# A change to a kernel

A Trainium2 kernel in Tile. Each change is traced through the code before it is run; then its result is given, and at the end why.

## The inputs

From the reference program:

~~~python
D_MODEL = 1024
BATCH = 1
SEQ = 256
DEPTH = 2
HEAD_DIM = 64
BLOCK = 128
ROPE_THETA = 10000.0
EPS = 1e-6
A_HEADS = 8
IDX_HEADS = 4
IDX_DIM = 64
TOPK_MAX = 256
B_Q_HEADS = 8
B_KV_HEADS = 2
WINDOW = 128
C_HEADS = 8
A_WIDTH = A_HEADS * HEAD_DIM
B_WIDTH = B_Q_HEADS * HEAD_DIM
B_KV_WIDTH = B_KV_HEADS * HEAD_DIM
C_WIDTH = C_HEADS * HEAD_DIM
SPLIT_SIZES = (
    A_WIDTH, A_WIDTH, A_WIDTH, A_WIDTH,
    IDX_HEADS * IDX_DIM, IDX_DIM, IDX_HEADS,
    B_WIDTH, B_KV_WIDTH, B_KV_WIDTH, B_WIDTH,
    C_WIDTH, C_WIDTH, C_WIDTH, C_WIDTH,
    D_MODEL, D_MODEL, D_MODEL,
)
D_IN = int(sum(SPLIT_SIZES))
SPLIT_OFFSETS = [int(o) for o in np.cumsum(SPLIT_SIZES)[:-1]]
CTX_LEN = 256
GRID_W = 64
N_MIXERS = 4
GROUP_W = D_MODEL // N_MIXERS
D_MIX = GROUP_W * N_MIXERS
HG_DK = 64
HG_DV = 64
HG_HEADS = GROUP_W // HG_DV
HG_CHUNK = 64
GA_HEADS = GROUP_W // HEAD_DIM
GA_KV = GA_HEADS // 2
DF_V = 64
DF_QK = DF_V // 2
DF_HEADS = GROUP_W // DF_V
WN_KV = WN_HEADS // 2
def setup_inputs(seed=0):
    out = dict(first_inputs(seed))
    for name, value in second_inputs(seed + 1).items():
        if name != "x":
            out[name + "_2"] = value
    return out
def setup_inputs(seed=0):
    import zlib
    import numpy as np
    out = dict(_drawn_inputs(seed))
    spreads = {}
    factors = {'norm_g': 8.0,
     'b_ada': 7.13,
     'sinks': 8.0,
     'w_br_a': 3.265,
     'w_br_b': 3.764,
     'final_g': 2.832,
     'ctx_2': 4.631,
     'b_ada_2': 8.0,
     'hg_lb_logits_2': 8.0,
     'hg_norm_g_2': 45.002,
     'ga_q_norm_g_2': 8.0,
     'ga_k_norm_g_2': 22.012,
     'df_lambda_2': 8.0,
     'df_subln_g_2': 64.0,
     'wn_sink_2': 64.0}
    for name, (base, spread) in spreads.items():
        noise = np.random.default_rng([zlib.crc32(name.encode()), seed]).standard_normal(out[name].shape)
        drawn = base * np.exp(spread * noise) if base else spread * noise
        out[name] = __import__('jax').numpy.asarray(drawn.astype(out[name].dtype))
    for name, factor in factors.items():
        out[name] = (out[name] * factor).astype(out[name].dtype)
    return out
~~~

## The kernel

This version passes the check below. Parts that the changes do not touch are left out, as marked.

~~~python
import math
from collections import deque
from contextlib import ExitStack
import concourse.bass as bass
import concourse.tile as tile
from concourse import mybir
F32 = mybir.dt.float32
F32R = mybir.dt.float32r
BF = mybir.dt.bfloat16
U8 = mybir.dt.uint8
AF = mybir.ActivationFunctionType
OP = mybir.AluOpType
AX = mybir.AxisListType
NEG = -1.0e30
FILL = -3.0e38
TAKEN = -3.3e38
TAKEN_TH = -3.2e38
EPS = 1e-6
LN_EPS = 1e-5
ALPHA = 4.0 ** 0.25
OFF1 = dict(aq=0, ak=512, av=1024, ag=1536, idx=2048, bq=2372, bkv=2884, bg=3140,
            cq=3652, ck=4164, cv=4676, cg=5188, ma=5700, mb=6724, mc=7748)
def _ap(t, base, dims):
    return bass.AP(tensor=t.tensor, offset=base.offset,
                   ap=[[base.ap[0][0], base.ap[0][1]]] + [list(d) for d in dims])
def _flat(t):
    n = len(t.shape)
    ax = "abcd"[:n - 1]
    return t.rearrange("p " + " ".join(ax) + " -> p (" + " ".join(ax) + ")")
_CF = (("cfill", (128,)), ("ctri", (128,)), ("cs64", (2, 2, 64)),
       ("cs32", (2, 2, 32)), ("dmask", (4,)))
_COLS = 188
_CB = (("identb", (128,), BF), ("bandm", (3, 128), BF), ("gmask", (5, 32), U8), ("gmask32", (128,), U8),
       ("gmask64", (128,), U8))
class Halves:
    def __init__(self, ts):
        self.ts = ts
    def __getitem__(self, i):
        _, k = i[:2]
        if isinstance(k, int):
            return self.ts[k // 4][(i[0], k % 4) + tuple(i[2:])]
        h = k.start // 4
        return self.ts[h][(i[0], slice(k.start - 4 * h, k.stop - 4 * h)) + tuple(i[2:])]
    def parts(self):
        return [(t, slice(4 * h, 4 * h + 4)) for h, t in enumerate(self.ts)]
def _parts(t):
    return t.parts() if isinstance(t, Halves) else [(t, slice(0, 8))]
class Net:
    BUFS = {"th": 3, "pe": 3, "ro": 3, "rstd": 1, "score": 1, "adas": 1, "cs": 1, "rc": 1, "g1": 1, "g2": 1, "g4": 1}
    def __init__(self, ctx, tc, I, out, dbg=None):
        self.tc, self.nc, self.I, self.out = tc, tc.nc, I, out
        self.dbg = dbg or (lambda *a: None)
        pool = lambda name, bufs, **k: ctx.enter_context(tc.tile_pool(name=name, bufs=bufs, **k))
        self.const = pool("const", 1)
        self.keep = pool("keep", 1)
        self.wr = pool("wr", 3)
        self.wh = pool("wh", 4)
        self.wl = pool("wl", 4)
        self.wk = pool("wk", 2)
        self.dram = pool("dram", 1, space=bass.MemoryType.DRAM)
        ps = bass.MemoryType.PSUM
        self.pj = pool("pj", 3, space=ps)
        self.lg = pool("lg", 2, space=ps)
        self.tr = pool("tr", 2, space=ps)
        self.py = pool("py", 1, space=ps)
        self.bg = deque()
        self.due = self.rate = 0.0
        self.spare = None
        self.nspare = 0
    def K(self, name, shape, dt=F32, tag=None):
        return self.keep.tile(shape, dt, name=name, tag=tag or name)
    def W(self, name, shape, dt=F32, tag=None):
        tag = tag or name
        return self.wk.tile(shape, dt, name=name, tag=tag, bufs=self.BUFS.get(tag))
    def P(self, pool, shape, dt=F32):
        return pool.tile(shape, dt, name="ps")
    def halves(self, name):
        return Halves([self.K(name + t, [128, 4, 256], tag=t) for t in ("t3a", "t3b")])
    def pair(self, name, tags):
        return tuple(self.K(name + s, [128, 8, 256], F32R, tag=t) for s, t in zip("hl", tags))
    def mm(self, o, l, r, start=True, stop=True):
        self.nc.tensor.matmul(o, l, r, start=start, stop=stop, skip_group_check=True)
    def T(self, o, i):
        n = i.shape[0]
        self.nc.tensor.transpose(o, i, self.ident[:n, :n])
    def split(self, h, l, x, eng="s"):
        if eng == "s":
            self.nc.scalar.activation(h, x, AF.Copy)
        else:
            self.nc.vector.tensor_copy(h, x)
        self.nc.vector.tensor_tensor(l, x, h, op=OP.subtract)
    def load_consts(self):
        nc, I, C = self.nc, self.I, self.const
        cols = C.tile([128, _COLS], F32, name="cols")
        nc.sync.dma_start(out=cols, in_=I["cols"])
        self.colB, self.colA = cols[:, 24:120], cols[:, 120:188]
        self.sel4 = C.tile([128, 128], F32, name="sel4")
        self.ones = C.tile([128, 128], F32, name="ones")
        self.mhalf = C.tile([128, 8], F32, name="mhalf")
        self.cs = C.tile([128, 8, 32], F32, name="cs")
        nc.vector.memset(self.cs, 0.0)
        th = self.W("cth", [128, 24], tag="af")
# ... lines 103 to 112 left out
    def load_cs1(self):
        cs1 = self.const.tile([128, 2, 2, 64], F32, name="cs1")
        self.nc.sync.dma_start(out=cs1, in_=self.I["cs1"])
        self.cs1 = cs1
    def more_consts(self):
        nc, I, C, V = self.nc, self.I, self.const, self.nc.vector
        cf = C.tile([128, sum(math.prod(n) for _, n in _CF)], F32, name="cf")
# ... lines 120 to 122 left out
        rows = C.tile([128, 280], F32, name="rows")
# ... lines 124 to 129 left out
        for name, shape in _CF:
# ... lines 131 to 137 left out
        for name, shape, dt in _CB:
            n = math.prod(shape)
            t = C.tile([128, n], dt, name="c_" + name)
# ... lines 141 to 145 left out
        self.nones = C.tile([128, 128], F32, name="nones")
        V.memset(self.nones, -1.0)
        self.nsink1 = C.tile([128, 16], F32, name="nsink1")
        V.tensor_scalar(self.nsink1, self.sink1, -1.0, None, op0=OP.mult)
        self.nsink2 = C.tile([128, 8], F32, name="nsink2")
# ... lines 151 to 154 left out
        sm = C.tile([128, 4], F32, name="lamsm")
        V.tensor_reduce(sm, pr, axis=AX.X, op=OP.add)
        nc.scalar.activation(sm, sm, AF.Exp)
        self.nlam = C.tile([128, 2], F32, name="nlam")
# ... lines 159 to 165 left out
        m = C.tile([128, 4], F32, name="lbm")
        V.tensor_tensor(m, lb[:, 0], lb[:, 1], op=OP.max)
        e = C.tile([128, 2, 4], F32, name="lbe")
# ... lines 169 to 173 left out
        lbs = C.tile([128, 2, 4], F32, name="lbs")
# ... lines 175 to 177 left out
        self.fB = C.tile([128, 2, 4], F32, name="fB")
        self.fA = C.tile([128, 2, 4], F32, name="fA")
        V.tensor_scalar(self.fB, lbs, -0.5, 0.5, op0=OP.mult, op1=OP.add)
        V.tensor_tensor(self.fA, self.fB, lbs, op=OP.add)
    def raw(self, ap, k0, c0, n, spare=False):
        if spare and self.spare:
            w = self.K("wsp", [128, 4, 256], tag=self.spare[self.nspare % len(self.spare)])
            self.nspare += 1
        else:
            w = self.wr.tile([128, 4, 256], F32, name="wr", tag="wr")
        self.nc.sync.dma_start(out=w[:, :, :n], in_=ap[k0 * 128:k0 * 128 + 512, c0:c0 + n].rearrange(
            "(k p) n -> p k n", p=128))
        return w
    def wtile(self, ap, c0, n=256, kt=8, pre=None):
        hs, ls = [], []
        for k in range(0, kt, 4):
            r = pre[k // 4] if pre else self.raw(ap, k, c0, n)
            h = self.wh.tile([128, 4, 256], F32R, name="wh", tag="wh")
            l = self.wl.tile([128, 4, 256], F32R, name="wl", tag="wl")
            self.split(h[:, :, :n], l[:, :, :n], r[:, :, :n])
            hs.append(h)
            ls.append(l)
        return tuple(lambda k, c=slice(0, n), t=t: t[k // 4][:, k % 4, c] for t in (hs, ls))
    def after_tile(self):
        self.due += self.rate
        while self.due >= 1 and self.bg:
            self.due -= 1
            self.bg.popleft()()
    def fill(self, n, tags):
        keep, self.spare = self.spare, tags
        for _ in range(min(n, len(self.bg))):
            self.bg.popleft()()
        self.spare = keep
    def proj_tok(self, w, n, u):
        p = self.P(self.pj, [128, 2, 256])
        for t in range(2):
            ts = slice(t * 128, t * 128 + 128)
            for k in range(8):
                for i, (a, b) in enumerate(((0, 0), (1, 0), (0, 1))):
                    self.mm(p[:, t, :n], u[a][:, k, ts], w[b](k), start=k == 0 and i == 0,
                            stop=k == 7 and i == 2)
        return p
    def proj_ch(self, w, u, kt=8):
        p = self.P(self.pj, [128, 2, 256])
        for j in range(2):
            cs = slice(j * 128, j * 128 + 128)
            for k in range(kt):
                for i, (a, b) in enumerate(((0, 0), (1, 0), (0, 1))):
                    self.mm(p[:, j, :], w[b](k, cs), u[a][:, k, :], start=k == 0 and i == 0,
                            stop=k == kt - 1 and i == 2)
        return p
    def ada(self, l, blk):
# ... lines 230 to 233 left out
        mod = self.const.tile([128, 24, nv], F32, name=f"mod{blk}{l}")
        def load(n):
            return [self.raw(wa, k, n * 256, 256, True) for k in (0, 4)]
# ... lines 237 to 253 left out
        return mod, [lambda ws=None, n=n: job(n, ws) for n in range(12)], load
    def chan_sum(self, x, square=False):
        p = self.P(self.lg, [128, 512])
        for k in range(8):
            if square and k % 2 == 0:
                q = self.W("th", [128, 2, 256])
                self.nc.scalar.activation(q, x[:, k:k + 2], AF.Square)
            g = 32 * (k % 4)
            self.mm(p[g:g + 32, :256], self.ones[:, :32], q[:, k % 2] if square else x[:, k], start=k < 4, stop=k >= 4)
        sb = self.W("cs", [128, 256])
        self.nc.scalar.activation(sb, p[:, :256], AF.Copy)
        return sb
    def mean_row(self, x):
        sb = self.chan_sum(x)
        p = self.P(self.lg, [128, 512])
        self.mm(p[:, :256], self.sel4, sb)
        return p[:, :256]
    def rstd_row(self, x, eps):
        V = self.nc.vector
# ... lines 273 to 286 left out
    def log_exp(self, ins):
        with self.tc.issue_after(ins.ins):
            p = self.nc.scalar.preload_act_table_set("natural_log_exp_and_others")
        return self.tc.issue_after(p.ins)
    def rstd_small(self, r, ss):
        self.nc.vector.tensor_scalar(r, ss, 1.0 / 64, EPS, op0=OP.mult, op1=OP.add)
        self.nc.gpsimd.tensor_tensor(r, r, self.mhalf[:, :r.shape[1]], op=OP.pow)
    def rope(self, dst, src, H, cs, D=64, axial=False, dup=False):
        V = self.nc.vector
        n = H * D
        src = src[:, :, :n]
# ... lines 298 to 320 left out
        else:
            V.tensor_tensor(dst, t1, b, op=OP.add)
    def tok_to_ch(self, dst, src, scale=1.0, n=2):
        p = self.P(self.tr, [128, 2, 2, 128])
        for j in range(n):
            for t in range(2):
                self.T(p[:, j, t], src[:, t, 128 * j:128 * j + 128])
        self.nc.scalar.activation(dst, p[:, :n].rearrange("p j t n -> p j (t n)"), AF.Copy, scale=scale)
    def probs(self, hs, L, logits, nm, ss, nsink=None):
        nc = self.nc
        nh = len(hs)
        p = self.P(self.lg, [128, nh, L])
        logits(p)
        sl = slice(hs[0], hs[-1] + 1, hs[1] - hs[0] if nh > 1 else 1)
        nmx = nm[:, sl]
        nc.vector.tensor_reduce(nmx, p, axis=AX.X, op=OP.max, negate=True)
        if nsink is not None:
            nc.vector.tensor_tensor(nmx, nmx, nsink[:, sl], op=OP.min)
        e = self.W("pe", [128, nh, L])
        for j, h in enumerate(hs):
            nc.scalar.activation(e[:, j, :], p[:, j, :], AF.Exp, bias=nm[:, h:h + 1], accum_out=ss[:, h:h + 1])
        return e
    def p_times_v(self, e, hs, L, y, v):
        nst = L // 128
        p = self.P(self.tr, [128, 4, 128])
        ef = e.rearrange("p h (s c) -> p (h s) c", c=128)
        nb = ef.shape[1]
        for b in range(nb):
            self.T(p[:, b, :], ef[:, b, :])
        pt = self.W("pt", [128, 4, 128])
        self.nc.scalar.activation(pt[:, :nb], p[:, :nb], AF.Copy)
        for j, h in enumerate(hs):
            for s in range(nst):
                self.mm(y[:, h, :], pt[:, j * nst + s, :], v(h, s), start=s == 0, stop=s == nst - 1)
    def softmax_scale(self, nm, ss, H, sink=None):
        nc = self.nc
        if sink is not None:
            es = self.W("es", [128, 8])[:, :H]
            nc.vector.tensor_tensor(es, nm, sink, op=OP.add)
            nc.scalar.activation(es, es, AF.Exp)
            nc.vector.tensor_tensor(ss, ss, es, op=OP.add)
        r = self.W("rec", [128, 8])[:, :H]
        nc.vector.reciprocal(r, ss)
        return r
    def y_scale(self, y, r, H, tag=None):
        ysb = self.K("ys", [128, H, 64], tag=tag) if tag else self.W("ysb", [128, H, 64])
        self.nc.vector.tensor_tensor(ysb, y, r[:, :, None].to_broadcast([128, H, 64]), op=OP.mult)
        return ysb
    def stat(self, name):
        return self.W(name, [128, 8])
    def gate_silu(self, dst, p):
        nc = self.nc
        th = self.W("th", [128, 2, 256])
        nc.scalar.activation(th, p, AF.Tanh, scale=0.5)
        nc.vector.scalar_tensor_tensor(dst, th, 1.0, p, op0=OP.add, op1=OP.mult)
    def affine_split(self, h, l, x, scale, bias, r=None):
        V = self.nc.vector
        for k in range(8):
            t = self.W("af", [128, 256])
            if r is None:
                V.tensor_scalar(t, x[:, k], scale[:, k:k + 1], None, op0=OP.mult)
            else:
                V.scalar_tensor_tensor(t, x[:, k], scale[:, k:k + 1], r, op0=OP.mult, op1=OP.mult)
            self.nc.scalar.activation(h[:, k], t, AF.Identity, bias=bias[:, k:k + 1])
            V.scalar_tensor_tensor(l[:, k], t, bias[:, k:k + 1], h[:, k], op0=OP.add, op1=OP.subtract)
    def block1(self, l, xT, mod, pre):
        nc, V, A = self.nc, self.nc.vector, self.nc.scalar
        wi = self.I["w_in"][l]
        r = self.rstd_row(xT, EPS)
        g1 = self.W("g1", [128, 8])
# ... lines 391 to 395 left out
        if l == 1:
            self.fill(4, ["a4", "a5", "a6", "g1", "g2", "g3", "t3a", "t3b"])
        def tiles(nm, n):
            for i in range(n):
                yield i, self.wtile(wi, OFF1[nm] + 256 * i)
                self.after_tile()
# ... lines 402 to 405 left out
        ro = self.W("ro", [128, 2, 4, 64])
# ... lines 407 to 413 left out
        ro = self.W("ro", [128, 2, 4, 64])
# ... lines 415 to 417 left out
        for t in range(2):
            L = 128 * (t + 1)
            S = self.W("score", [128, 256])[:, :L]
# ... lines 421 to 441 left out
        for nm, dst, sc in (("aq", aqT, 0.125), ("ak", akT, 1.0)):
# ... lines 443 to 451 left out
        gT = {m: self.K("g" + m, [128, 4, 256], tag=t) for m, t in (("a", "g1"), ("b", "g2"), ("c", "g3"))}
        Y = {m: tuple(self.K("y" + m + s, [128, 4, 256], F32R, tag=t) for s, t in zip("hl", tg))
             for m, tg in (("a", ("a1", "a2")), ("c", ("a4", "a5")), ("b", ("a7", "a3")))}
        def gate(m):
            for i, w in tiles(m + "g", 2):
                self.gate_silu(gT[m][:, 2 * i:2 * i + 2], self.proj_ch(w, u))
# ... lines 458 to 461 left out
        for nm, dst, sc in (("cq", cqT, 0.125), ("ck", ckT, 1.0)):
# ... lines 463 to 489 left out
        acc = self.K("mga", [128, 8, 256], tag="at")
        for mi, m in enumerate("acb"):
            thm = self.K("thm", [128, 8, 256], tag=("t1", "t2")[mi % 2])
            for i, w in tiles("m" + m, 4):
# ... lines 494 to 496 left out
            for n in range(4):
                cs = slice(2 * n, 2 * n + 2)
                p = self.proj_ch(self.wtile(self.I["w_br_" + m][l], 256 * n, kt=4), Y[m], kt=4)
                t = acc[:, cs] if m == "a" else self.W("th", [128, 2, 256])
                V.scalar_tensor_tensor(t, thm[:, cs], 1.0, p, op0=OP.add, op1=OP.mult)
                if m != "a":
                    V.tensor_tensor(acc[:, cs], acc[:, cs], t, op=OP.add)
                if m == "b":
                    self.split(mg[0][:, cs], mg[1][:, cs], acc[:, cs])
                if n % 2:
                    self.after_tile()
        g4 = self.W("g4", [128, 8])
        V.tensor_scalar(g4, mod[:, 16:24, 0], 0.25, None, op0=OP.mult)
        for n in range(4):
            w = self.wtile(self.I["w_out"][l], 256 * n)
            p = self.proj_ch(w, mg)
            for j in range(2):
                k = 2 * n + j
                V.scalar_tensor_tensor(xT[:, k], p[:, j], g4[:, k:k + 1], xT[:, k], op0=OP.mult, op1=OP.add)
            self.after_tile()
        self.dbg(f"x{l}", xT)
    def finish1(self, ys, gT, Y):
        for t in range(2):
            p = self.P(self.tr, [128, 4, 128])
            src = ys[t].rearrange("p h d -> p (h d)")
            for j in range(4):
                self.T(p[:, j, :], src[:, 128 * j:128 * j + 128])
            ts = slice(t * 128, t * 128 + 128)
            y = self.W("th", [128, 4, 128])
            self.nc.vector.tensor_tensor(y, p, gT[:, :, ts], op=OP.mult)
            self.split(Y[0][:, :, ts], Y[1][:, :, ts], y)
    def causal_softmax(self, H, tags, qT, kT, v, mask, sink=None, nsink=None):
        ys = []
        for t in range(2):
            L = 128 * (t + 1)
            nh = 512 // L
            nm, ss = self.stat("nm"), self.stat("ss")
            y = self.P(self.py, [128, H, 64])
            m = mask(t)
            for g in range(H // nh):
                h0 = g % 2 + 2 * nh * (g // 2)
                hs = list(range(h0, h0 + 2 * nh, 2))
                def logits(p):
                    for j, h in enumerate(hs):
                        b = 64 * (h % 2)
                        self.mm(p[:, j, :], qT[b:b + 64, h // 2, t * 128:t * 128 + 128], kT(h)[:, :L],
                                start=j == 0, stop=False)
                    self.mm(p, self.identb, m[:, None, :L].to_broadcast([128, nh, L]), start=False, stop=True)
                e = self.probs(hs, L, logits, nm, ss, nsink)
                self.p_times_v(e, hs, L, y, v)
            r = self.softmax_scale(nm, ss, H, sink)
            ys.append(self.y_scale(y, r, H, tags[t]))
        return ys
    def stick(self, qT, kT, v, g, Y):
        nc, V, A = self.nc, self.nc.vector, self.nc.scalar
        sl = [(slice(None), slice(None), slice(128 * s, 256)) for s in range(2)]
        for q in range(2):
            es = self.K("ste", [128, 4, 2, 256], tag="at")
            for a in range(2):
                b = 64 * a
                ps = []
                x = self.K("stx", [128, 768], tag=("s3", "n2")[a])
                xs = [x[:, :512].rearrange("p (j t) -> p j t", j=2), x[:, 512:].rearrange("p (j t) -> p j t", j=2)]
                for s in range(2):
                    p = self.P(self.lg, [128, 2, 256])
                    for j in range(2):
                        c = 2 * q + j
                        self.mm(p[:, j, 128 * s:], kT[b:b + 64, c, s * 128:s * 128 + 128],
                                qT[b:b + 64, c, 128 * s:], start=j == 0, stop=False)
                    self.mm(p[:, :, 128 * s:128 * s + 128], self.identb,
                            self.bandm[:, 0:1].to_broadcast([128, 2, 128]), start=False, stop=True)
                    ps.append(p)
                    ins = A.activation(xs[s], p[sl[s]], AF.Abs)
                with self.log_exp(ins):
                    A.activation(x, x, AF.Exp, scale=-1.0)
                    A.activation(x, x, AF.Ln, bias=1.0)
                for s in range(2):
                    V.scalar_tensor_tensor(xs[s], ps[s][sl[s]], 0.0, xs[s], op0=OP.max, op1=OP.add)
                for s in range(2):
                    self.mm(ps[s][sl[s]], self.ctri, xs[s], start=False, stop=True)
                    if s == 0:
                        self.mm(ps[0][sl[1]], self.nones, xs[1], start=False, stop=True)
                    A.activation(es[:, 2 * a + s][sl[s]], ps[s][sl[s]], AF.Exp)
            y = self.P(self.py, [128, 2, 256])
            for j in range(2):
                for s in range(2):
                    for a in range(2):
                        h = 2 * (2 * q + j) + a
                        self.mm(y[64 * a:64 * a + 64, j, 128 * s:], v[:, s, 64 * h:64 * h + 64],
                                es[:, 2 * a + s, j, 128 * s:], start=s == 0, stop=s == 1)
            yt = self.W("th", [128, 2, 256])
            V.tensor_tensor(yt, y, g[:, 2 * q:2 * q + 2], op=OP.mult)
            self.split(Y[0][:, 2 * q:2 * q + 2], Y[1][:, 2 * q:2 * q + 2], yt)
    def mod_cols(self, g, b, mod, v):
        V = self.nc.vector
# ... lines 592 to 603 left out
    def residual(self, n, r, g, b, name):
        V = self.nc.vector
# ... lines 606 to 618 left out
        d = self.dram.tile([128, 8, 256], F32, name=name)
# ... lines 620 to 622 left out
    def norm_layer(self, x):
        V = self.nc.vector
        s = self.mean_row(x)
        for k in range(0, 8, 2):
            V.scalar_tensor_tensor(x[:, k:k + 2], s[:, None, :].to_broadcast([128, 2, 256]), -1.0 / 1024,
                                   x[:, k:k + 2], op0=OP.mult, op1=OP.add)
        return self.rstd_row(x, LN_EPS)
    def forget(self, l, d, p, FT, KT):
        V = self.nc.vector
        th = self.W("th", [128, 2, 256])
        self.nc.scalar.activation(th, p, AF.Tanh, scale=0.5)
        for c in range(2):
            i = 2 * d + c
            V.tensor_scalar(FT[:, 1 - d, c], th[:, c], self.fB[:, l, i:i + 1], self.fA[:, l, i:i + 1],
                            op0=OP.mult, op1=OP.add)
        V.tensor_scalar(KT[:, d], FT[:, 1 - d], -0.5, 0.5, op0=OP.mult, op1=OP.add)
    def gla(self, FT, KT, QT, out, state, S0, v, atag, ytag):
        nc, V, A = self.nc, self.nc.vector, self.nc.scalar
        if out:
# ... lines 642 to 645 left out
        def rhs(h, t0, w, b):
            a = QT[64 * (h % 2):64 * (h % 2) + 64, 0, h // 2, t0:t0 + 1]
            return _ap(QT, a, [[2 * b, w // (2 * b)], [512 + b, 2], [1, b]])
        def small(lhs, rh, first, mask):
            for a in range(2):
# ... lines 651 to 659 left out
                else:
                    V.copy_predicated(cmp_[:, a].rearrange("p c t n -> p (c t) n"),
                                      mask[:, None, :].to_broadcast([128, 4, 32]),
                                      p.rearrange("p c t n -> p (c t) n"))
        def diag_view(a, base, st):
            return _ap(att, att[:, 0, a, 0, base:base + 1], [[256, 2], [st, 2], [1, 128]])
        if out:
# ... lines 667 to 712 left out
        if state:
# ... lines 714 to 727 left out
            for a in range(2):
                r = slice(64 * a, 64 * a + 64)
                A.activation(ns[r, :, r], p[r, :, r], AF.Copy)
        if not out:
            return None, ns
        y = self.P(self.py, [128, 2, 4, 64])
        for t in range(2):
            first = True
            if S0 is not None:
                for d in range(2):
                    for ct in range(2):
                        self.mm(y[:, t, 2 * ct:2 * ct + 2], QT[:, 1 - d, ct, 128 * t:128 * t + 128],
                                S0[:, 2 * d + ct], start=first, stop=False)
                        first = False
            for h in range(4):
                for s in range(2):
                    self.mm(y[:, t, h], att[:, s, h % 2, h // 2, 128 * t:128 * t + 128],
                            v(s, h // 2)[:, 64 * (h % 2):64 * (h % 2) + 64], start=first, stop=h == 3 and s == 1)
                    first = False
        y = y.rearrange("p t h d -> p (t h) d")
        ss = self.sumsq(y)
        r = self.W("rec", [128, 8])
        self.rstd_small(r, ss)
        return self.y_scale(y, r, 8, ytag), ns
    def sumsq(self, y):
        sq = self.W("th", [128, 8, 64])
        self.nc.scalar.activation(sq, y, AF.Square)
        ss = self.W("ssq", [128, 8])
        self.nc.vector.tensor_reduce(ss, sq, axis=AX.X, op=OP.add)
        return ss
    def gqa(self, qT, kT, k0, L, v, ytag, masks=None, sink=None, nsink=None):
        nh = 512 // L
        nm, ss = self.stat("nm"), self.stat("ss")
        y = self.P(self.py, [128, 8, 64])
        for t in range(2):
            ts = slice(4 * t, 4 * t + 4)
            for g in range(4 // nh):
                hs = [g] if nh == 1 else [g, g + 2]
                def logits(p):
                    for j, h in enumerate(hs):
                        b = 64 * (h % 2)
                        self.mm(p[:, j, :], qT[b:b + 64, h // 2, t * 128:t * 128 + 128],
                                kT[b:b + 64, h // 2, k0:k0 + L], start=j == 0, stop=masks is None)
                    if masks is not None:
                        m, st = masks[t]
                        self.mm(p[:, :, 128 * st:128 * st + 128], self.identb, m, start=False, stop=True)
                e = self.probs(hs, L, logits, nm[:, ts], ss[:, ts], nsink)
                self.p_times_v(e, hs, L, y[:, ts], v)
        if sink is not None:
            for t in range(2):
                ts = slice(4 * t, 4 * t + 4)
                es = self.W("es", [128, 8])[:, :4]
                self.nc.vector.tensor_tensor(es, nm[:, ts], sink, op=OP.add)
                self.nc.scalar.activation(es, es, AF.Exp)
                self.nc.vector.tensor_tensor(ss[:, ts], ss[:, ts], es, op=OP.add)
        return self.y_scale(y, self.softmax_scale(nm, ss, 8), 8, ytag)
    def diff(self, l, qT, kT, k0, L, v, ytag):
        V = self.nc.vector
        y = self.P(self.py, [128, 8, 64])
        r = self.W("rec", [128, 8])
        for t in range(2):
            nm, ss = self.stat("nm"), self.stat("ss")
            for h in range(4):
                qz = self.W("qz", [128, 2, 128])
                ct = h // 2
                mo = 2 * (h % 2)
                V.tensor_tensor(qz, qT[:, ct:ct + 1, t * 128:t * 128 + 128].to_broadcast([128, 2, 128]),
                                self.dmask[:, mo:mo + 2, None].to_broadcast([128, 2, 128]), op=OP.mult)
                es = []
                for ms in ([[0], [1]] if L == 512 else [[0, 1]]):
                    def logits(p):
                        for j, m in enumerate(ms):
                            self.mm(p[:, j, :], qz[:, m], kT[:, ct, k0:k0 + L])
                    e = self.probs([2 * h + m for m in ms], L, logits, nm, ss)
                    es += [e[:, j, :] for j in range(len(ms))]
                c = self.W("dc", [128, 1])
                V.reciprocal(c, ss[:, 2 * h + 1:2 * h + 2])
                V.scalar_tensor_tensor(c, ss[:, 2 * h:2 * h + 1], self.nlam[:, l:l + 1], c, op0=OP.mult, op1=OP.mult)
                V.scalar_tensor_tensor(es[0], es[1], c, es[0], op0=OP.mult, op1=OP.add)
                self.p_times_v(es[0][:, None, :], [0], L, y[:, 4 * t + h:4 * t + h + 1], lambda _, s, h=h: v(h, s))
            V.reciprocal(r[:, 4 * t:4 * t + 4], ss[:, 0:8:2])
        sq = self.sumsq(y)
        V.tensor_tensor(sq, sq, r, op=OP.mult)
        V.tensor_tensor(sq, sq, r, op=OP.mult)
        self.rstd_small(sq, sq)
        V.tensor_tensor(r, r, sq, op=OP.mult)
        return self.y_scale(y, r, 8, ytag)
    def finish2(self, ys, g, gain=None):
        V = self.nc.vector
        p = self.P(self.tr, [128, 2, 2, 128])
        src = ys.rearrange("p (t h) d -> p t (h d)", t=2)
        for j in range(2):
            for t in range(2):
                self.T(p[:, j, t], src[:, t, 128 * j:128 * j + 128])
        p = p.rearrange("p j t n -> p j (t n)")
        if gain is None:
            V.tensor_tensor(g, p, g, op=OP.mult)
        else:
            V.scalar_tensor_tensor(g, p, gain, g, op0=OP.mult, op1=OP.mult)
    def qk_gain(self, l):
        V = self.nc.vector
        out = []
        for g in (self.gq, self.gk):
# ... lines 831 to 833 left out
            for tt in range(2):
                V.tensor_tensor(t[:, tt, 0], self.cs64[:, tt, 0], gl, op=OP.mult)
                V.tensor_tensor(t[:, tt, 1].rearrange("p (b a d) -> p b a d", b=2, a=2),
                                self.cs64[:, tt, 1].rearrange("p (b a d) -> p b a d", b=2, a=2), gs, op=OP.mult)
            out.append(t)
        return out
    def block2(self, l, R, H, mod, context_done):
        nc, V, A = self.nc, self.nc.vector, self.nc.scalar
        wi = self.I["w_in_2"][l]
        st = ("c", "x")
        qs = st if l == 0 else ("x",)
        si = {"x": 0, "c": 1}
        key = {s: slice(256 * si[s], 256 * si[s] + 256) for s in st}
# ... lines 847 to 849 left out
        G, ys, FT, KT, QT, ai, S0 = {}, {}, {}, {}, {}, {}, {}
# ... lines 851 to 854 left out
        def streams(w, ss, act):
            for s in ss:
                act(s, w)
            self.after_tile()
        def gate(m):
            streams(self.wtile(wi, 2816 + 256 * m), qs, lambda s, w: self.gate_silu(
                G[s][:, 2 * m:2 * m + 2], self.proj_ch(w, H[s])))
# ... lines 862 to 874 left out
        def scan(s):
            ys["A", s], S0[s] = self.gla(FT[s], KT[s], QT[s], s in qs, s == "c", S0["c"] if s == "x" else None,
                                         lambda tt, c: ai[s][:, tt, 128 * c:128 * c + 128], tag["at" + s], tag["A" + s])
# ... lines 878 to 890 left out
        def q_b(s, w):
            xn = normed(self.proj_tok(w, 256, H[s]), 4)
            ro = self.W("ro", [128, 2, 4, 64])
            if s == "x":
                self.rope(ro, xn, 4, csq, axial=True)
            else:
                V.tensor_tensor(ro, xn.rearrange("p t (h d) -> p t h d", d=64),
                                self.gq[:, None, None, 64 * l:64 * l + 64].to_broadcast([128, 2, 4, 64]), op=OP.mult)
            self.tok_to_ch(qB[:, si[s]], f2(ro), 0.125)
        def kv_b(s, w):
            p = self.proj_tok(w, 256, H[s])
            A.activation(vB[:, 2 * si[s]:2 * si[s] + 2], p[:, :, 128:], AF.Copy)
            xn = normed(p, 2)
            ro = self.W("ro", [128, 2, 4, 64])
            rk = ro.rearrange("p t (k a) d -> p t k a d", a=2)
            if s == "x":
                self.rope(rk, xn, 2, csk, axial=True, dup=True)
            else:
                for t in range(2):
                    V.tensor_tensor(rk[:, t], xn[:, t].rearrange("p (k d) -> p k d", k=2)[:, :, None]
                                    .to_broadcast([128, 2, 2, 64]),
                                    self.gk[:, None, None, 64 * l:64 * l + 64].to_broadcast([128, 2, 2, 64]), op=OP.mult)
            self.tok_to_ch(kB[:, :, key[s]], f2(ro))
        def mixer_b(s):
            k0, L = k0L[s]
            vo = 2 * si[s]
            ys["B", s] = self.gqa(qB[:, si[s]], kB, k0, L,
                                  lambda h, q: vB[:, vo + q, 64 * (h // 2):64 * (h // 2) + 64], tag["B" + s])
        def qk_c(s, w, dst):
            p = self.proj_tok(w, 256, H[s])
            ro = self.W("ro", [128, 2, 4, 64])
            if s == "x":
                self.rope(f2(ro).rearrange("p t (h d) -> p t h d", d=32), p, 8, self.cs32, D=32, axial=True)
            else:
                A.activation(f2(ro), p, AF.Copy)
            self.tok_to_ch(dst, f2(ro))
        def mixer_c(s):
            k0, L = k0L[s]
            vo = 2 * si[s]
            ys["C", s] = self.diff(l, qC[:, si[s]], kC, k0, L, lambda h, q: vC[:, vo + q, 64 * h:64 * h + 64],
                                   tag["C" + s])
        def q_d(s, w):
            p = self.proj_tok(w, 256, H[s])
            ro = self.W("ro", [128, 2, 4, 64])
            if s == "x":
                self.rope(ro, p, 4, self.cs64, axial=True)
            else:
                A.activation(f2(ro), p, AF.Copy)
            self.tok_to_ch(qD[:, si[s]], f2(ro), 0.125)
        def kv_d(s, w):
            p = self.proj_tok(w, 256, H[s])
            A.activation(vD[:, 2 * si[s]:2 * si[s] + 2], p[:, :, 128:], AF.Copy)
            ro = self.W("ro", [128, 2, 4, 64])
            rk = ro.rearrange("p t (k a) d -> p t k a d", a=2)
            if s == "x":
                self.rope(rk, p, 2, self.cs64, axial=True, dup=True)
            else:
                for t in range(2):
                    A.activation(rk[:, t], p[:, t, :128].rearrange("p (k d) -> p k d", k=2)[:, :, None]
                                 .to_broadcast([128, 2, 2, 64]), AF.Copy)
            self.tok_to_ch(kD[:, :, key[s]], f2(ro))
        def mixer_d(s):
            k0, L = k0L[s]
            vo = 2 * si[s]
            ys["D", s] = self.gqa(qD[:, si[s]], kD, k0, L,
                                  lambda h, q: vD[:, vo + q, 64 * (h // 2):64 * (h // 2) + 64], tag["D" + s],
                                  masks=[(self.bandm[:, 1], 1), (self.bandm[:, 2], 0)] if s == "x" else None,
                                  sink=self.sink2[:, 4 * l:4 * l + 4], nsink=self.nsink2[:, 4 * l:4 * l + 4])
        sub = self.W("sub", [128, 1])
        V.tensor_scalar(sub, self.colA[:, 58 + l:59 + l], 1.0 - self.lam_init[l], None, op0=OP.mult)
        gains = {"A": self.colA[:, 56 + l:57 + l], "B": None, "C": sub, "D": None}
        def finish(s):
            for i, m in enumerate("ABCD"):
                self.finish2(ys[m, s], G[s][:, 2 * i:2 * i + 2], gains[m])
        g2 = self.W("g2", [128, 8, 2])
        V.tensor_scalar(g2, mod[:, 16:24], 0.5, None, op0=OP.mult)
        def output(s):
            Y = self.pair("y" + s, {"x": ("uh", "ul"), "c": ("t1", "t2")}[s])
            for k in range(0, 8, 2):
                self.split(Y[0][:, k:k + 2], Y[1][:, k:k + 2], G[s][:, k:k + 2])
            X = self.K("Xx", [128, 8, 256], tag="xT") if s == "x" else self.halves("X")
            for t, ks in _parts(X):
                nc.sync.dma_start(out=t, in_=R[s][:, ks])
            for n in range(4):
                w = self.wtile(self.I["w_out_2"][l], 256 * n)
                p = self.proj_ch(w, Y)
                for j in range(2):
                    k = 2 * n + j
                    V.scalar_tensor_tensor(X[:, k], p[:, j], g2[:, k, si[s]:si[s] + 1], X[:, k],
                                           op0=OP.mult, op1=OP.add)
                self.after_tile()
# ... lines 982 to 985 left out
        vB = self.K("vB", [128, 4, 128], tag=tag["vB"])
        for ss in first:
# ... lines 988 to 1009 left out
        vD = self.K("vD", [128, 4, 128], tag="s3")
# ... lines 1011 to 1031 left out
def build(ctx, tc, I, out, dbg=None):
    N = Net(ctx, tc, I, out, dbg)
    nc = N.nc
    def flush(left=0):
        while len(N.bg) > left:
            N.bg.popleft()()
# ... lines 1038 to 1041 left out
    N.ident = N.const.tile([128, 128], F32, name="ident")
# ... lines 1043 to 1060 left out
    X = N.halves("cT")
    for t, ks in X.parts():
        nc.sync.dma_start(out=t, in_=I["ctx_2"][:, ks])
    H, R = {}, {}
    def stream(l, s, x, r, g, b, mod):
        H[s] = N.pair("h" + s, {"x": ("uh", "ul"), "c": ("t1", "t2")}[s])
        sc, bi = N.mod_cols(g, b, mod, 0 if s == "x" else 1)
        N.affine_split(H[s][0], H[s][1], x, sc, bi, r)
        if s == "x" or l == 0:
            R[s] = N.residual(x, r, g, b, f"res{s}{l}")
# ... lines 1071 to 1076 left out
    def context_done(x, r):
        flush()
        stream(1, "c", x, r, *ln(0), nmod)
# ... lines 1080 to 1088 left out
_INS = ["w_ada", "w_in", "w_br_a", "w_br_b", "w_br_c", "w_out", "w_in_2", "w_out_2", "w_ada_2"]
# ... lines 1090 to 1103 left out
def _constants():
# ... lines 1105 to 1108 left out
    def table(cos_ang, dim, signs):
        a = cos_ang.astype(np.float64)
        c, s = np.cos(a).astype(f), (np.sin(a).astype(f) * signs).astype(f)
        return np.ascontiguousarray(np.stack([c, s], 1).reshape(2, 128, 2, dim).transpose(1, 0, 2, 3))
# ... lines 1113 to 1115 left out
    for dim in (64, 32):
        d = dim // 2
        inv = np.power(10000.0, -np.arange(0, d, 2) / d).astype(f)
        row, col = np.repeat(np.arange(4, dtype=f), 64), np.tile(np.arange(64, dtype=f), 4)
        r, c = row[:, None] * inv, col[:, None] * inv
        out[f"cs{dim}"] = table(np.concatenate([r, r, c, c], 1), dim,
                                np.tile(np.repeat([-1, 1], d // 2), 2).astype(f))
    p, q = i[:, None], i[None, :]
    add = lambda ok: np.where(ok, 0.0, NEG)
# ... lines 1125 to 1137 left out
def kernel(**inputs):
# ... lines 1139 to 1143 left out
    I = {n: nc.dram_tensor(n, a.shape, mybir.dt.from_np(a.dtype), kind="ExternalInput").ap()
         for n, a in arrays.items()}
    out = nc.dram_tensor("out", (128, 8, 256), F32, kind="ExternalOutput").ap()
# ... lines 1147 to 1152 left out
~~~

## The check

Each version is built for the chip and then run in the instruction-level simulator with its race detector on. The run must end, and the outputs must be finite and agree with the reference within bounds. A version can fail by a data race, a semaphore race, a deadlock, NaN or inf, wrong values, a read of memory that it has not written, or a refusal by the build. The simulator fills memory that was never written with NaN and refuses most reads of bytes that still belong to an earlier tile. Tile gives a tile its slot at its first write; tiles of one tag take their slots in the order in which the code first writes them, while other ready work may be reordered; a deadlock over slots is found when the kernel is built.

## Change 1, to the kernel above

~~~diff
--- before.py
+++ after.py
@@ -46,7 +46,7 @@
 def _parts(t):
     return t.parts() if isinstance(t, Halves) else [(t, slice(0, 8))]
 class Net:
-    BUFS = {"th": 3, "pe": 3, "ro": 3, "rstd": 1, "score": 1, "adas": 1, "cs": 1, "rc": 1, "g1": 1, "g2": 1, "g4": 1}
+    BUFS = {"th": 3, "pe": 3, "ro": 2, "rt2": 1, "pt": 4, "rstd": 1, "score": 1, "adas": 1, "cs": 1, "rc": 1, "g1": 1, "g2": 1, "g4": 1}
     def __init__(self, ctx, tc, I, out, dbg=None):
         self.tc, self.nc, self.I, self.out = tc, tc.nc, I, out
         self.dbg = dbg or (lambda *a: None)
@@ -517,35 +517,59 @@
         self.dbg(f"x{l}", xT)
     def finish1(self, ys, gT, Y):
         for t in range(2):
-            p = self.P(self.tr, [128, 4, 128])
-            src = ys[t].rearrange("p h d -> p (h d)")
-            for j in range(4):
-                self.T(p[:, j, :], src[:, 128 * j:128 * j + 128])
             ts = slice(t * 128, t * 128 + 128)
             y = self.W("th", [128, 4, 128])
-            self.nc.vector.tensor_tensor(y, p, gT[:, :, ts], op=OP.mult)
+            self.nc.vector.tensor_tensor(y, ys[t], gT[:, :, ts], op=OP.mult)
             self.split(Y[0][:, :, ts], Y[1][:, :, ts], y)
+    def weights_t(self, e, hs, L, nm, ss, sink=None):
+        nc = self.nc
+        sl = slice(hs[0], hs[-1] + 1, hs[1] - hs[0] if len(hs) > 1 else 1)
+        if sink is not None:
+            es = self.W("es", [128, 8])[:, sl]
+            nc.vector.tensor_tensor(es, nm[:, sl], sink[:, sl], op=OP.add)
+            nc.scalar.activation(es, es, AF.Exp)
+            nc.vector.tensor_tensor(ss[:, sl], ss[:, sl], es, op=OP.add)
+        r = self.W("rec", [128, 8])
+        nc.vector.reciprocal(r[:, sl], ss[:, sl])
+        for j, h in enumerate(hs):
+            nc.vector.tensor_scalar(e[:, j], e[:, j], r[:, h:h + 1], None, op0=OP.mult)
+        p = self.P(self.tr, [128, 4, 128])
+        ef = e.rearrange("p h (s c) -> p (h s) c", c=128)
+        nb = ef.shape[1]
+        for b in range(nb):
+            self.T(p[:, b, :], ef[:, b, :])
+        pt = self.W("pt", [128, 4, 128])
+        nc.scalar.activation(pt[:, :nb], p[:, :nb], AF.Copy)
+        return pt
     def causal_softmax(self, H, tags, qT, kT, v, mask, sink=None, nsink=None):
         ys = []
         for t in range(2):
             L = 128 * (t + 1)
-            nh = 512 // L
+            nh, nst = 512 // L, t + 1
             nm, ss = self.stat("nm"), self.stat("ss")
-            y = self.P(self.py, [128, H, 64])
+            y = self.P(self.py, [128, 4, 128])
             m = mask(t)
-            for g in range(H // nh):
-                h0 = g % 2 + 2 * nh * (g // 2)
-                hs = list(range(h0, h0 + 2 * nh, 2))
-                def logits(p):
-                    for j, h in enumerate(hs):
-                        b = 64 * (h % 2)
-                        self.mm(p[:, j, :], qT[b:b + 64, h // 2, t * 128:t * 128 + 128], kT(h)[:, :L],
-                                start=j == 0, stop=False)
-                    self.mm(p, self.identb, m[:, None, :L].to_broadcast([128, nh, L]), start=False, stop=True)
-                e = self.probs(hs, L, logits, nm, ss, nsink)
-                self.p_times_v(e, hs, L, y, v)
-            r = self.softmax_scale(nm, ss, H, sink)
-            ys.append(self.y_scale(y, r, H, tags[t]))
+            for g in range(0, H // nh, 2):
+                pts = []
+                for a in range(2):
+                    h0 = a + nh * g
+                    hs = list(range(h0, h0 + 2 * nh, 2))
+                    def logits(p):
+                        for j, h in enumerate(hs):
+                            b = 64 * (h % 2)
+                            self.mm(p[:, j, :], qT[b:b + 64, h // 2, t * 128:t * 128 + 128], kT(h)[:, :L],
+                                    start=j == 0, stop=False)
+                        self.mm(p, self.identb, m[:, None, :L].to_broadcast([128, nh, L]), start=False, stop=True)
+                    e = self.probs(hs, L, logits, nm, ss, nsink)
+                    pts.append(self.weights_t(e, hs, L, nm, ss, sink))
+                for j in range(nh):
+                    for s in range(nst):
+                        for a in range(2):
+                            h = a + nh * g + 2 * j
+                            self.mm(y[64 * a:64 * a + 64, h // 2], v(h, s), pts[a][:, j * nst + s],
+                                    start=s == 0, stop=s == nst - 1)
+            ys.append(self.K("ys", [128, 4, 128], tag=tags[t]))
+            self.nc.scalar.activation(ys[t], y, AF.Copy)
         return ys
     def stick(self, qT, kT, v, g, Y):
         nc, V, A = self.nc, self.nc.vector, self.nc.scalar
@@ -756,13 +780,12 @@
         self.nc.vector.tensor_reduce(ss, sq, axis=AX.X, op=OP.add)
         return ss
     def gqa(self, qT, kT, k0, L, v, ytag, masks=None, sink=None, nsink=None):
-        nh = 512 // L
-        nm, ss = self.stat("nm"), self.stat("ss")
-        y = self.P(self.py, [128, 8, 64])
+        nh, nst = 512 // L, L // 128
+        y = self.P(self.py, [128, 2, 256])
         for t in range(2):
-            ts = slice(4 * t, 4 * t + 4)
-            for g in range(4 // nh):
-                hs = [g] if nh == 1 else [g, g + 2]
+            nm, ss = self.stat("nm"), self.stat("ss")
+            pts = {}
+            for hs in ([[0, 2], [1, 3]] if nh == 2 else [[h] for h in range(4)]):
                 def logits(p):
                     for j, h in enumerate(hs):
                         b = 64 * (h % 2)
@@ -771,16 +794,19 @@
                     if masks is not None:
                         m, st = masks[t]
                         self.mm(p[:, :, 128 * st:128 * st + 128], self.identb, m, start=False, stop=True)
-                e = self.probs(hs, L, logits, nm[:, ts], ss[:, ts], nsink)
-                self.p_times_v(e, hs, L, y[:, ts], v)
-        if sink is not None:
-            for t in range(2):
-                ts = slice(4 * t, 4 * t + 4)
-                es = self.W("es", [128, 8])[:, :4]
-                self.nc.vector.tensor_tensor(es, nm[:, ts], sink, op=OP.add)
-                self.nc.scalar.activation(es, es, AF.Exp)
-                self.nc.vector.tensor_tensor(ss[:, ts], ss[:, ts], es, op=OP.add)
-        return self.y_scale(y, self.softmax_scale(nm, ss, 8), 8, ytag)
+                e = self.probs(hs, L, logits, nm, ss, nsink)
+                pt = self.weights_t(e, hs, L, nm, ss, sink)
+                for j, h in enumerate(hs):
+                    pts[h] = pt[:, j * nst:j * nst + nst]
+                if h % 2:
+                    for c in range(h // 2 if nh == 1 else 0, h // 2 + 1):
+                        for s in range(nst):
+                            for a in range(2):
+                                self.mm(y[64 * a:64 * a + 64, c, 128 * t:128 * t + 128], v(c, s),
+                                        pts[2 * c + a][:, s], start=s == 0, stop=s == nst - 1)
+        ys = self.K("ys", [128, 2, 256], tag=ytag)
+        self.nc.scalar.activation(ys, y, AF.Copy)
+        return ys
     def diff(self, l, qT, kT, k0, L, v, ytag):
         V = self.nc.vector
         y = self.P(self.py, [128, 8, 64])
@@ -814,6 +840,9 @@
         return self.y_scale(y, r, 8, ytag)
     def finish2(self, ys, g, gain=None):
         V = self.nc.vector
+        if len(ys.shape) == 3 and ys.shape[2] == 256:
+            V.tensor_tensor(g, ys, g, op=OP.mult)
+            return
         p = self.P(self.tr, [128, 2, 2, 128])
         src = ys.rearrange("p (t h) d -> p t (h d)", t=2)
         for j in range(2):
@@ -915,7 +944,7 @@
             k0, L = k0L[s]
             vo = 2 * si[s]
             ys["B", s] = self.gqa(qB[:, si[s]], kB, k0, L,
-                                  lambda h, q: vB[:, vo + q, 64 * (h // 2):64 * (h // 2) + 64], tag["B" + s])
+                                  lambda c, q: vB[:, vo + q, 64 * c:64 * c + 64], tag["B" + s])
         def qk_c(s, w, dst):
             p = self.proj_tok(w, 256, H[s])
             ro = self.W("ro", [128, 2, 4, 64])
@@ -953,7 +982,7 @@
             k0, L = k0L[s]
             vo = 2 * si[s]
             ys["D", s] = self.gqa(qD[:, si[s]], kD, k0, L,
-                                  lambda h, q: vD[:, vo + q, 64 * (h // 2):64 * (h // 2) + 64], tag["D" + s],
+                                  lambda c, q: vD[:, vo + q, 64 * c:64 * c + 64], tag["D" + s],
                                   masks=[(self.bandm[:, 1], 1), (self.bandm[:, 2], 0)] if s == "x" else None,
                                   sink=self.sink2[:, 4 * l:4 * l + 4], nsink=self.nsink2[:, 4 * l:4 * l + 4])
         sub = self.W("sub", [128, 1])
~~~

### Trace

1. The hunks, in order.
 - `BUFS`: `ro` goes from 3 to 2, `rt2` to 1, `pt` from the pool's 2 to 4.
 - `finish1`: the four transposes go; `ys[t]` is multiplied by `gT[:, :, ts]` directly.
 - `weights_t` is new: tags `es`, `rec`, `pt`, one `tr` tile, in-place scaling of `e`.
 - `causal_softmax`: `y` becomes `[128, 4, 128]`, written at partitions `64 * a`; `ys` is an ACT copy into `tags[t]`.
 - `gqa`: `y` becomes `[128, 2, 256]`, `nm`/`ss` are taken per `t`, and `v` takes `(c, s)`.
 - `finish2`: early return for a last dim of 256.
 - Two `v` lambdas in `block2` are re-indexed by `c`.

2. Space and slots from `BUFS`. `pt` is `[128, 4, 128]` fp32, 2048 bytes per partition, so two more slots add 4096. `ro` is `[128, 2, 4, 64]` fp32, also 2048, so one slot less gives back 2048. The allocation of `rt2` sits in the left-out part of `rope`, so its size is not printed; a slot of the 2x256 size would balance the sum exactly. The other tags keep their size: `ys` was `[128, 8, 64]` and is now `[128, 4, 128]` or `[128, 2, 256]`, 512 elements each. The total cannot be formed from the printed lines.

3. Can the smaller counts block? Every printed `block2` use of `ro` fills it and hands it to `tok_to_ch` before the next `ro`, so one live tile plus one in production fits 2. In `block1` two `ro` appear around left-out lines; even both alive fit two slots. For `rt2`, a block would need two tiles alive inside one `rope` call; those lines are left out and carry no finding.

4. Head lists in `causal_softmax`, run by hand with H = 8. At t=0, L=128, nh=4, `range(0, 2, 2)` gives g=0; a=0 gives 0,2,4,6 and a=1 gives 1,3,5,7. At t=1, nh=2, `range(0, 4, 2)` gives g=0,2; the lists are 0,2 / 1,3 / 4,6 / 5,7. These are the old sets. The write index `h = a + nh * g + 2 * j` gives 4,6 for g=2, a=0, matching `hs[j]`, and `pts[a][:, j * nst + s]` picks block (j, s) of the flattening `(h s)`. Last trip: g=2, j=1, a=1, h=7, column 3, partitions 64..127. All eight heads over 4 columns and 2 halves are written, so the copy reads no unwritten byte.

5. Is the product oriented correctly? The stationary operand is `v(h, s)`, keys by 64, and the moving operand is `pt`, keys by 128 queries. The Trainium skill's tensor engine page gives `lhsT.T @ rhs`, so the result is 64 dims by 128 queries. It lands at `y[64 * a:64 * a + 64, h // 2]`: partition 64a+d of chunk h//2 is channel 64h+d. The old transposes of `p h d -> p (h d)` put the same channel there, so `finish1` agrees with `gT`.

6. Do the start flags destroy open sums? `y` is 512 fp32 per partition, one bank. For t=1, j=0 the order is (s0,a0) start, (s0,a1) start, (s1,a0) add, (s1,a1) add. The skill's PSUM page says the clear covers the bank in the 32-partition quadrants written. a=0 touches quadrants 0 and 1, a=1 touches 2 and 3, so the second start leaves the first sum's bits alone. The next j starts after both sums close; only bits are cleared, and finished data stays. Could a=0 matmuls run ahead while `pts[1]` is pending? Their own order remains s0, s1, then next j, on one queue. Row tiles do not differ, since K is 128 throughout.

7. `weights_t`, operand by operand. For 1,3,5,7, `sl` is `slice(1, 8, 2)`, within 8 columns; for `gqa` it reaches `slice(1, 4, 2)`, within the four-wide `sink2` slice. `nm[:, sl]` is written by `tensor_reduce` in `probs`, and `ss` column by column through `accum_out`, before this call. The reciprocal reads only `ss[:, sl]`, so unwritten columns stay unread. Is the sink term right? `nm` is min(-max, -sink), hence `nm + sink` is the exponent the old code used. Scaling each row of `e` by `r[:, h:h+1]` before the transpose equals scaling y after, because query is the partition there. All of these operands are SBUF fp32 from partition 0, and the copy from PSUM runs on ScalarE, which may read it.

8. `gqa` loops. With nh=2, lists [0,2] then [1,3]; `if h % 2` sits outside the inner loop, so it tests the last h: 2 skips, 3 runs c=0 and c=1. `pts` then holds 0,2,1,3. With nh=1, h=1 gives `range(0, 1)` and h=3 gives `range(1, 2)`: each c once. For L=512, `pt[:, 0:4]` supplies four s blocks; for L=256, `j * nst` is 0 or 2. Sums for one c close before the next starts in the same quadrants. Column `128 * t` covers both query halves, so all of y is written.

9. Lambdas and `finish2`. The old `h // 2` for heads 2c and 2c+1 is c, so `64 * c` selects the same kv head. Result partition 64a+d, chunk c, token 128t+q agrees with `G[s][:, 2 * i:2 * i + 2]`. The branch tests `shape[2] == 256`; `gla` and `diff` return last dim 64 and keep the old path. Mixers B and D carry gain None, so nothing is skipped.

10. Slots held across calls. Two `pt` views live per pair, against four slots; `diff` still uses one at a time. `e` is released by its transposes, `tr` by the ACT copy, and `py` by the copy into `ys`, none of which needs a later tile of the tag that it frees. `nm`/`ss` per t have two slots, freed when that t's last reciprocal is done. The `ys` tags are first written at the same place in code as before, with one slot each, and the readers (`finish1`, `finish2`) follow. No cycle shows.

11. Is a half-array product at partition 64 a legal form? `stick` issues `y[64 * a:64 * a + 64, j, 128 * s:]` with a 64-wide v slice; independently, the skill's tensor engine page allows output starts of 0/32/64/96 matching the column tile.

12. Weighing. The riskiest new access is the a-interleaved accumulation in one bank, closed by the quadrant-wise clear together with `start=s == 0`. What remains open is unseen: the `rt2` use and callers in `mixer_a`. The forecast is a pass.

Verdict before the run: it passes the check (chance of passing: 84 in 100).

### Result

The version passed the check.

## Why change 1 passed

A near version failed with a data race:

~~~text
PsumBankConflict: PSUM bank conflict (core 0): PE WRITE(ps_10298) and the earlier PE WRITE(ps_10298) both use PSUM bank 3, partitions 0-31, and nothing orders them: the earlier instruction is PE instruction #6694 and engine PE is only synchronized with PE instructions through #6637. PSUM collision: two Tensor Engine matmuls from different row tiles (stationary operands at SBUF partitions 0 and 64, tiling mode 64x128) write the same PSUM bank quadrant (partitions 0-127 and 0-127) without ordering. The PE array runs different row tiles of one tiling mode concurrently; on trn2 this is NRT error 1004 (PSUM_COLLISION) at 4 or more fp32 columns per matmul and silently wrong sums at 1-2 columns.
[cut]
~~~

From that version to this one:

~~~diff
--- before.py
+++ after.py
@@ -785,23 +785,24 @@
         for t in range(2):
             nm, ss = self.stat("nm"), self.stat("ss")
-            for c in range(2):
-                pts = {}
-                for hs in ([[2 * c, 2 * c + 1]] if nh == 2 else [[2 * c], [2 * c + 1]]):
-                    def logits(p):
-                        for j, h in enumerate(hs):
-                            b = 64 * (h % 2)
-                            self.mm(p[:, j, :], qT[b:b + 64, c, t * 128:t * 128 + 128], kT[b:b + 64, c, k0:k0 + L],
-                                    start=j == 0, stop=masks is None)
-                        if masks is not None:
-                            m, st = masks[t]
-                            self.mm(p[:, :, 128 * st:128 * st + 128], self.identb, m, start=False, stop=True)
-                    e = self.probs(hs, L, logits, nm, ss, nsink)
-                    pt = self.weights_t(e, hs, L, nm, ss, sink)
+            pts = {}
+            for hs in ([[0, 2], [1, 3]] if nh == 2 else [[h] for h in range(4)]):
+                def logits(p):
                     for j, h in enumerate(hs):
-                        pts[h % 2] = pt[:, j * nst:j * nst + nst]
-                for s in range(nst):
-                    for a in range(2):
-                        self.mm(y[64 * a:64 * a + 64, c, 128 * t:128 * t + 128], v(c, s), pts[a][:, s],
-                                start=s == 0, stop=s == nst - 1)
+                        b = 64 * (h % 2)
+                        self.mm(p[:, j, :], qT[b:b + 64, h // 2, t * 128:t * 128 + 128],
+                                kT[b:b + 64, h // 2, k0:k0 + L], start=j == 0, stop=masks is None)
+                    if masks is not None:
+                        m, st = masks[t]
+                        self.mm(p[:, :, 128 * st:128 * st + 128], self.identb, m, start=False, stop=True)
+                e = self.probs(hs, L, logits, nm, ss, nsink)
+                pt = self.weights_t(e, hs, L, nm, ss, sink)
+                for j, h in enumerate(hs):
+                    pts[h] = pt[:, j * nst:j * nst + nst]
+                if h % 2:
+                    for c in range(h // 2 if nh == 1 else 0, h // 2 + 1):
+                        for s in range(nst):
+                            for a in range(2):
+                                self.mm(y[64 * a:64 * a + 64, c, 128 * t:128 * t + 128], v(c, s),
+                                        pts[2 * c + a][:, s], start=s == 0, stop=s == nst - 1)
         ys = self.K("ys", [128, 2, 256], tag=ytag)
         self.nc.scalar.activation(ys, y, AF.Copy)
~~~

The easiest place to break is the `logits` closure in `gqa`. Its stationary operand `qT[b:b + 64, h // 2, ...]` has 64 rows starting at `b = 64 * (h % 2)`, so an even and an odd head sit in different row tiles. `probs` takes one `lg` tile of nh × L = 512 fp32, one bank, and every head in `hs` writes all 128 partitions of it.

With L = 256 this version uses `[[0, 2], [1, 3]]`: both heads of a tile share `b` (0,0 or 64,64). With L = 512 each tile holds one head. `causal_softmax` keeps the same parity through its step of 2.

The near version used `[[2 * c, 2 * c + 1]]`, so j=0 read partition 0 and j=1 partition 64 into one tile. The message names stationary operands at 0 and 64, mode 64x128, one tile `ps_10298` in bank 3; among the lines that differ, only those two matmuls fit that description. Both the message and the skill's PSUM page state the rule: different row tiles of one tiling mode may not write one bank × quadrant unordered, and queue order alone does not separate them.

The new `y` products are safe for another reason: K is 128, and `64 * a` selects column tiles on disjoint quadrants.

On a chip. No chip run of this version is shown, and a pass in the simulator leaves that open.

The trace in hindsight. The forecast was right. Step 8 traced `[0,2] then [1,3]`, but only to index `pts`; step 4 noted that the causal lists were the old sets. Neither asked why parity is kept. Step 6 raised row tiles for `y` alone, where K is indeed 128; the logits product, with 64 rows at 0 or 64, went untested, so the decisive risk was passed over rather than closed. Steps 2 and 3 rested on left-out lines for `rt2`, and step 12 on those of `mixer_a`; the pass settles that the build found space and no slot deadlock.

To carry over. When heads are regrouped so that several K=64 matmuls fill one PSUM tile, list the start partition of each stationary operand: all those K=64 writers of one tiling mode in one bank × quadrant must share a row tile unless something orders them.
